# A change to a kernel

A Trainium2 kernel in raw Bass. Each change is traced through the code before it is run; then its result is given, and at the end why.

## The inputs

From the reference program:

~~~python
D_MODEL = 1024
BATCH = 1
SEQ = 512
DEPTH = 2
CTX_LEN = 256
GRID_W = 64
POOL_WINDOWS = (2, 4, 8, 16)
POOL_GROUPS = len(POOL_WINDOWS)
POOL_GROUP_DIM = D_MODEL // 8
POOL_DIM = POOL_GROUPS * POOL_GROUP_DIM
MLA_HEADS = 8
QK_NOPE = 64
QK_ROPE = 32
V_DIM = 64
Q_LORA = D_MODEL // 4
KV_LORA = D_MODEL // 8
QK_DIM = QK_NOPE + QK_ROPE
KV_OFF = POOL_DIM + Q_LORA
MIX_IN = POOL_DIM + Q_LORA + KV_LORA + QK_ROPE
MIX_OUT = POOL_DIM + MLA_HEADS * V_DIM
ROPE_THETA = 10000.0
Q_BLOCK = 128
CONV_WIDTH = 31
N_EXPERTS = 16
EXPERT_FF = D_MODEL
CAPACITY_FACTOR = 2
EPS = 1e-6
N_EVEN = (DEPTH + 1) // 2
N_ODD = DEPTH // 2
kernel_name = "hybrid_pool_mla_conformer_ecmoe_dit"
_drawn_inputs = setup_inputs
def setup_inputs(seed: int = 0) -> dict:
    key = jax.random.key(seed)
    ks = jax.random.split(key, 32)
    nrm = lambda k, shape, s: jax.random.normal(k, shape, jnp.float32) * s
    D, L = D_MODEL, DEPTH
    return {
        "x": nrm(ks[0], (BATCH, SEQ, D), 1.0),
        "c": nrm(ks[1], (BATCH, D), 1.0),
        "ctx": nrm(ks[2], (BATCH, CTX_LEN, D), 1.0),
        "c_ctx": nrm(ks[3], (D,), 1.0),
        "ada_w": nrm(ks[4], (L, D, 6 * D), 0.5 * D ** -0.5),
        "ada_b": nrm(ks[5], (L, 6 * D), 0.02),
        "norm1_g": 1.0 + nrm(ks[6], (L, D), 0.02),
        "norm2_g": 1.0 + nrm(ks[7], (L, D), 0.02),
        "mix_w_in": nrm(ks[8], (N_EVEN, D, MIX_IN), D ** -0.5),
        "pool_w": nrm(ks[9], (N_EVEN, POOL_GROUPS, POOL_GROUP_DIM, POOL_GROUP_DIM), POOL_GROUP_DIM ** -0.5),
        "pool_scale": 1.0 + nrm(ks[10], (N_EVEN, POOL_DIM), 0.1),
        "q_norm_g": 1.0 + nrm(ks[11], (N_EVEN, Q_LORA), 0.02),
        "kv_norm_g": 1.0 + nrm(ks[12], (N_EVEN, KV_LORA), 0.02),
        "w_uq": nrm(ks[13], (N_EVEN, Q_LORA, MLA_HEADS * QK_DIM), Q_LORA ** -0.5),
        "w_ukv": nrm(ks[14], (N_EVEN, KV_LORA, MLA_HEADS * (QK_NOPE + V_DIM)), KV_LORA ** -0.5),
        "mix_w_out": nrm(ks[15], (N_EVEN, MIX_OUT, D), MIX_OUT ** -0.5),
        "conv_w_pw1": nrm(ks[16], (N_ODD, D, 2 * D), D ** -0.5),
        "conv_b_pw1": nrm(ks[17], (N_ODD, 2 * D), 0.02),
        "conv_w_dw": nrm(ks[18], (N_ODD, CONV_WIDTH, D), CONV_WIDTH ** -0.5),
        "conv_b_dw": nrm(ks[19], (N_ODD, D), 0.02),
        "conv_ln_g": 1.0 + nrm(ks[20], (N_ODD, D), 0.02),
        "conv_ln_b": nrm(ks[21], (N_ODD, D), 0.02),
        "conv_w_pw2": nrm(ks[22], (N_ODD, D, D), D ** -0.5),
        "conv_b_pw2": nrm(ks[23], (N_ODD, D), 0.02),
        "router_w": nrm(ks[24], (L, D, N_EXPERTS), D ** -0.5),
        "exp_wg": nrm(ks[25], (L, N_EXPERTS, D, EXPERT_FF), D ** -0.5),
        "exp_wu": nrm(ks[26], (L, N_EXPERTS, D, EXPERT_FF), D ** -0.5),
        "exp_wd": nrm(ks[27], (L, N_EXPERTS, EXPERT_FF, D), EXPERT_FF ** -0.5),
        "final_g": 1.0 + nrm(ks[28], (D,), 0.02),
    }
def setup_inputs(seed=0):
    import zlib
    import numpy as np
    out = dict(_drawn_inputs(seed))
    spreads = {}
    factors = {'ctx': 6.266,
     'c_ctx': 2.984,
     'norm1_g': 8.0,
     'norm2_g': 6.322,
     'q_norm_g': 8.0,
     'kv_norm_g': 8.0,
     'conv_b_pw1': 28.027,
     'conv_b_dw': 26.583,
     'conv_ln_g': 37.239,
     'conv_ln_b': 53.746,
     'conv_b_pw2': 28.82,
     'final_g': 7.479}
    for name, (base, spread) in spreads.items():
        noise = np.random.default_rng([zlib.crc32(name.encode()), seed]).standard_normal(out[name].shape)
        drawn = base * np.exp(spread * noise) if base else spread * noise
        out[name] = __import__('jax').numpy.asarray(drawn.astype(out[name].dtype))
    for name, factor in factors.items():
        out[name] = (out[name] * factor).astype(out[name].dtype)
    return out
~~~

## The kernel

This version passes the check below. Parts that the changes do not touch are left out, as marked.

~~~python
import concourse.bass as bass
import numpy as np
from concourse import mybir
from contextlib import ExitStack
D = 1024
N = 512
NCTX = 256
T = N // 128
CT = NCTX // 128
KT = T + CT
K8 = D // 128
HEADS = 8
# ... lines 13 to 15 left out
QK = NOPE + ROPE
# ... lines 17 to 29 left out
EXPERTS = 16
PAIRS = EXPERTS // 2
# ... lines 32 to 34 left out
SLOTS = 6
SLOT_WORDS = 4096
NB = 6
VEC_ROWS = 2 * K8 + 4 + 2 + 1
WINDOWS = ((0, 98), (98, 98), (196, 98), (294, 75), (369, 98), (467, 45))
# ... lines 40 to 42 left out
def window_tiles(w):
    first, size = WINDOWS[w]
# ... lines 45 to 58 left out
FREQS = 64
# ... lines 60 to 62 left out
def conv_tables():
# ... lines 64 to 69 left out
        last = np.cos(angle * ((at[:, None] * nyquist) % 128))
        return even, odd, last
    def packed(at):
        even, odd, last = waves(at)
        return even, np.where(freq == 0, last, odd)
    tab = np.zeros((128, TAB_WORDS))
    for i, (w, t) in enumerate(WINDOW_PARTS):
        first, size = WINDOWS[w]
# ... lines 78 to 111 left out
def product_and_route(kind):
    first = "V" if kind == "pw2" else "S"
    o = [(kind, (0, 0), "V"), (kind, (0, 1), "V")]
    if kind == "mix":
        o += conditioning(3)
    for t in range(1, T):
        o += [(kind, (t, 0), "V")]
        if t == 1:
            o += [("hT", (0, 0), first), ("shift", (), "V")]
        if t == T - 1:
            o += [("affT", (0,), "S")]
        o += [("hT", (t - 1, 1), "V")]
        if t == T - 1:
            o += conditioning(HOLES[kind == "pw2"])
        o += [("score", (t - 1,), "S"), ("hT", (t, 0), "S"), ("logit", (t - 1,), "V")]
        o += [(kind, (t, 1), "V")]
    o += [("hT", (T - 1, 1), "V"), ("score", (T - 1,), "S"), ("logit", (T - 1,), "V"), ("affT", (1,), "V")]
    return o + [("slotT", (), "V")]
def mix_items():
    return product_and_route("mix")
def conv_items():
    def pair(kind, i):
        return [(kind, (i, 0), "V"), (kind, (i, 1), "V")]
    def turn(t):
        return [("h1T", (t, 0), "V"), ("h1T", (t, 1), "S")]
    def swish(w):
        return [("lnT", (w, 0), "S"), ("lnT", (w, 1), "S")]
# ... lines 139 to 147 stand in the diff
        g, a = glu(t, 0)
        o += [g] + conditioning(MIDDLE[t - 1]) + pair("fwd", t - 1) + [a] + pair("inv", t - 1)
        g, a = glu(t, 1)
        o += [g, a] + swish(t - 1)
    g, a = glu(3, 0)
    o += [g] + conditioning(MIDDLE[2]) + pair("fwd", 2) + [a] + pair("inv", 2)
# ... lines 154 to 161 stand in the diff
PLACES = {(n >= IN_L1, kind, args): n for n, (kind, args, _) in enumerate(ITEMS)}
def place(layer, kind, *args):
    return PLACES[(layer == 1, kind, args)]
def banks():
    out, owner = {}, {}
    def take(n, bank):
        out[n] = bank, owner.get(bank)
        owner[bank] = n
    turn = list(range(NB + 1))
    for n, item in enumerate(L0):
        if item[:2] in FIRST_HALVES:
            turn.remove(2 + FIRST_HALVES[item[:2]])
        if item[0] == "zpool":
            take(n, 2 + item[1][0])
            turn.append(2 + item[1][0])
        elif item[:2] == ("xT", (K8 - 1,)):
            out[n] = 7, None
        else:
            take(n, turn[0])
            turn.append(turn.pop(0))
# ... lines 182 to 188 stand in the diff
    return BANKS[n]
def drains(engine, through):
    return sum(e == engine for _, _, e in ITEMS[:through + 1])
PLACED = SLOTS + 3
SPARE = {n: n % PLACED - SLOTS for n in range(12 * (PAIRS - 1)) if n % PLACED >= SLOTS}
LAST_SPARED = max(SPARE)
SPARE_WORK = 3
SPARE_ONCE = 5
# ... lines 197 to 202 stand in the diff
         + [("moe0", n) for n in range(12 * PAIRS) if n not in SPARED]
         + [("pw1", q) for q in range(4)] + [("mid", 0), ("mid", 1)] + [("pw2", 0), ("pw2", 1)]
         + [("hole", 2), ("hole", 3)]
         + [("moe1", n) for n in range(12 * PAIRS) if n not in SPARED])
GRANULE = {name: g for g, name in enumerate(ORDER)}
G_MIXIN, G_MIXOUT, G_PW1, G_PW2 = (GRANULE[(name, 0)] for name in ("mixin", "mixout", "pw1", "pw2"))
MOE_GRANULES = 12 * PAIRS
def by_quarters(j, q):
    return (j == 0 and q < 2) or j == PAIRS - 1
# ... lines 212 to 218 stand in the diff
        return place(0, "ada", i)
    if name == "pw1":
        return place(1, ("pwg", "pwa")[i % 2], T - 1, i // 2)
    return {"mixin": place(0, "zlat", T - 1), "mixout": place(0, "mix", T - 1, i),
            "pw2": place(1, "pw2", T - 1, i)}[name]
class Chain:
    def __init__(self, eng, sem):
        self.eng, self.sem, self.n = eng, sem, 0
    def __call__(self, ins):
        self.n += 1
        ins.then_inc(self.sem, 1)
        self.eng.wait_ge(self.sem, self.n)
def build(nc, x_in, c_in, ctx_in, cctx_in, ada_w, ada_b, norm1_g, norm2_g, mix_w_in, pool_w, pool_scale,
# ... lines 232 to 238 left out
    with stack:
        def sb(name, shape):
            return stack.enter_context(nc.sbuf_tensor(name, shape, fp32))
        def sem(name):
            return stack.enter_context(nc.semaphore(name))
        ring = sb("ring", [128, SLOTS, SLOT_WORDS])
        x = sb("x", [128, T, D])
        xn = sb("xn", [128, T, D])
        hT = sb("hT", [128, K8, N])
        ident = sb("ident", [128, 128])[:, :]
# ... lines 249 to 255 left out
        amp = sb("amp", [128, 2, 2, 2, K8])
# ... lines 257 to 262 left out
        g1_row = sb("g1_row", [128, D])
# ... lines 264 to 269 left out
        rstd = sb("rstd", [128, 22])
# ... lines 271 to 331 left out
        xsT = cut(K8, 128)
        hot = cut(N)
        y_rows = cut(D)
# ... lines 335 to 380 left out
        xs_rows = xn[:, 0, :]
# ... lines 382 to 384 left out
        PS = stack.enter_context(nc.psum_tensor("PS", [128, 8, N], fp32))
        first_bias_in = sem("first_bias_in")
        edges_in, pads_set, pooled = map(sem, ("edges_in", "pads_set", "pooled"))
        pool_rows_in, router_in, early_sum, mix_sum, mid_sum, hole_sum = map(
            sem, ("pool_rows_in", "router_in", "early_sum", "mix_sum", "mid_sum", "hole_sum"))
        cond_in, consts_in, params_in, small_in, attn_w_in = map(
            sem, ("cond_in", "consts_in", "params_in", "small_in", "attn_w_in"))
        x_arrived = [sem(f"x_arrived{t}") for t in range(T)]
        ctx_arrived = [sem(f"ctx_arrived{t}") for t in range(CT)]
        modulated_v, modulated_s = sem("modulated_v"), sem("modulated_s")
        slot_in = [sem(f"slot_in{q}") for q in range(SLOTS)]
        spare_in = [sem(f"spare_in{i}") for i in range(5)]
        moe_used = sem("moe_used")
        ones_set, cond_ready, filled, drained_v, drained_s = map(
            sem, ("ones_set", "cond_ready", "filled", "drained_v", "drained_s"))
        drained = {"V": drained_v, "S": drained_s}
        v_chain, p_chain = sem("v_chain"), sem("p_chain")
        ssq_ready, rstd_ready, xn_ready = map(sem, ("ssq_ready", "rstd_ready", "xn_ready"))
        cols_ready, gates_saved, g1_in, g2_in = map(sem, ("cols_ready", "gates_saved", "g1_in", "g2_in"))
        late_filled, late_rows, late_turned, late_summed, late_added, section_summed = map(
            sem, ("late_filled", "late_rows", "late_turned", "late_summed", "late_added", "section_summed"))
        lat_ssq_ready, lat_rstd_ready = sem("lat_ssq_ready"), sem("lat_rstd_ready")
        q_staged, k_staged, v_staged, q_projected, k_projected, q_nope_done, k_nope_done, q_rope_done = map(
            sem, ("q_staged", "k_staged", "v_staged", "q_projected", "k_projected", "q_nope_done", "k_nope_done",
                  "q_rope_done"))
        max_step, scores_ready, bias_ready, exp_done, recip_done, exp_scaled, pT_ready, pT_drained, o_ready, o_done = map(
            sem, ("max_step", "scores_ready", "bias_ready", "exp_done", "recip_done", "exp_scaled", "pT_ready",
                  "pT_drained", "o_ready", "o_done"))
        odd_keys_set = sem("odd_keys_set")
        aff_exp_done, aff_ready, slots_ready = map(sem, ("aff_exp_done", "aff_ready", "slots_ready"))
        shift_ready, ranked = sem("shift_ready"), sem("ranked")
# ... lines 416 to 421 stand in the diff
                  "scat_added"))
        tables_in, sig_done, ln_stats_done, ln_rstd_done, ln_ready, bias_in, bias_added = map(
            sem, ("tables_in", "sig_done", "ln_stats_done", "ln_rstd_done", "ln_ready", "bias_in", "bias_added"))
        final_in, out_ready, out_done = sem("final_in"), sem("out_ready"), sem("out_done")
        block = stack.enter_context(nc.Block())
        NORM = {("n1", 0): 0, "ctx": 4, ("n2", 0): 6, ("n1", 1): 10, ("n2", 1): 14, "final": 18}
# ... lines 428 to 433 left out
        def half_column(rows, k):
            at = D // 2 * (k // 4)
            return rows[:, at + k % 4:at + D // 2:4]
        def slot(g):
            return ring[:, g % SLOTS, :]
        @block.sync
        def _(sp):
            for t in range(T):
                sp.dma_start(x[:, t, :], x_in[0, t * 128:(t + 1) * 128, :]).then_inc(x_arrived[t], 16)
                if t == 0:
                    sp.dma_start(ident, small_tab[:, 0:128]).then_inc(consts_in, 16)
            def slot_free(g):
                before = g - SLOTS
                while ORDER[before][0] == "none":
                    before -= SLOTS
                if ORDER[before][0] == "moe0":
                    sp.wait_ge(moe_used, ORDER[before][1] + 1)
                elif ORDER[before][0] == "moe1":
                    sp.wait_ge(moe_used, MOE_GRANULES + ORDER[before][1] + 1)
                elif ORDER[before][0] == "late":
                    sp.wait_ge(late_filled, 2 * LATE)
                elif ORDER[before][0] == "mid":
                    sp.wait_ge(mid_sum, K8 * (len(MIDDLE) - 1) + K8 // 2 * (ORDER[before][1] + 1))
                elif ORDER[before][0] == "hole":
                    sp.wait_ge(hole_sum, K8 // 2 * (ORDER[before][1] + 1))
                elif ORDER[before] in (("ada", 4), ("ada", 5)):
                    sp.wait_ge(early_sum, K8 // 2 * (ORDER[before][1] - 3))
                elif ORDER[before] in (("ada", 6), ("ada", 7)):
                    sp.wait_ge(mix_sum, K8 // 2 * (ORDER[before][1] - 5))
                else:
                    sp.wait_ge(filled, last_use(before) + 1)
            def load(g, parts):
                if g >= SLOTS:
                    slot_free(g)
                for dst, src in parts:
                    sp.dma_start(dst, src).then_inc(slot_in[g % SLOTS], 16)
            def load_rows(g, section, b):
                l, at = divmod(section, SECTIONS // 2)
                rows = ada_w[l, :, :].rearrange("(p h k) n -> h p k n", h=2, k=4)
# ... lines 473 to 481 left out
            def load_router(l):
                rows = router_w[l, :, :].rearrange("(h p i) e -> h p i e", h=2, i=4)
# ... lines 484 to 523 left out
            for b in range(2):
                slot_free(G_LATE + b)
                sp.dma_start(late_slot(b), ada_blocks(0)[EARLY, b, :, :, :]).then_inc(slot_in[(G_LATE + b) % SLOTS], 16)
            def load_granule(l, j, q, dst, arrived):
# ... lines 528 to 533 left out
                rows = src[j, :, q % 2, q // 2 % 2, :]
                if not isinstance(dst, tuple):
                    sp.dma_start(dst, rows).then_inc(arrived, 16)
                    return
                width = 4 * D // len(dst)
                for i, part in enumerate(dst):
                    sp.dma_start(part, rows[:, i * width:(i + 1) * width]).then_inc(arrived, 16)
            def spare_free(l, i):
                if i in (0, 2, 3) and l == 0:
                    sp.wait_ge(o_done, HEADS)
                elif i == 0:
                    sp.wait_ge(drained_v, drains("V", place(1, "inv", len(WINDOWS) - 1, 1)))
                elif i == 1:
                    sp.wait_ge(filled, place(l, "score", T - 1) + 1)
                elif i in (2, 3):
                    sp.wait_ge(filled, place(1, "lnT", len(WINDOWS) - 1, 1) + 1)
                else:
# ... lines 551 to 560 stand in the diff
            def load_experts(l):
                for n in FIRST_LOADS[l]:
                    if n in (SPARE_WORK, SPARE_ONCE):
                        i = 3 + (n == SPARE_ONCE)
                        spare_free(l, i)
# ... lines 566 to 571 left out
                for n in range(len(FIRST_LOADS[l]), MOE_GRANULES):
                    if n == G2_BEFORE:
                        sp.wait_ge(moe_used, MOE_GRANULES * l + SPARE_ONCE + 1)
                        sp.wait_ge(gates_saved, 16 * (2 + 2 * l))
                        sp.dma_start(g2_row[:, :], gates_dram[l][1].unsqueeze(0).to_broadcast([128, D])).then_inc(g2_in, 16)
                    if n in SPARE:
                        sp.wait_ge(moe_used, MOE_GRANULES * l + n - PLACED + 1)
# ... lines 579 to 581 left out
            for i in range(1, LATE):
                l, at = divmod(EARLY + i, SECTIONS // 2)
                for b in range(2):
                    sp.wait_ge(late_filled, 2 * i + b - 1)
                    sp.dma_start(late_slot(b), ada_blocks(l)[at, b, :, :, :])\
                      .then_inc(slot_in[(G_LATE + b) % SLOTS], 16)
# ... lines 588 to 595 left out
            sp.wait_ge(moe_used, LAST_SPARED + 1)
# ... lines 597 to 606 left out
            def load_middle(i, b):
                rows = ada_w[1, :, :].rearrange("(p h k) n -> h p k n", h=2, k=4)
                at = (MIDDLE[i] - SECTIONS // 2) * D
                sp.dma_start(slot(G_MID + b).rearrange("p (k n) -> p k n", k=4), rows[b, :, :, at:at + D])\
                  .then_inc(slot_in[(G_MID + b) % SLOTS], 16)
# ... lines 612 to 637 left out
        def _(pe):
            def wait_granule(g):
                pe.wait_ge(slot_in[g % SLOTS], arrivals(g))
            def transpose(o, i, rows=128):
                return nc.tensor.transpose(o, i, ident[0:rows, 0:rows])
# ... lines 643 to 656 left out
            def pool_half(g):
                n = place(0, "zpool", g)
                bank, before = bank_of(n)
# ... lines 660 to 693 left out
            def window_back(w, h, p, bank):
                size = WINDOWS[w][1]
                rows = slice(FREQS * h, FREQS * (h + 1))
# ... lines 697 to 702 left out
            def fill(n):
                l = n >= IN_L1
                kind, args, _ = ITEMS[n]
                bank, before = bank_of(n)
# ... lines 707 to 786 left out
                elif kind in ("hT", "h1T"):
# ... lines 788 to 792 left out
                    rows = x if kind == "hT" else xn
# ... lines 794 to 842 left out
                    pe.wait_ge(drained_v, drains("V", place(1, "pwa", tiles[-1], 1)))
# ... lines 844 to 881 left out
            S = [PS[:, 2 * b:2 * b + 2, :].rearrange("p a b -> p (a b)") for b in range(2)]
# ... lines 883 to 910 left out
            def turn(h, qt):
                pe.wait_ge(exp_scaled, 4 * h + qt + 1)
                if not (isinstance(h, int) and h == 0 and qt == 0):
                    pe.wait_ge(pT_drained, 4 * h + qt)
                for k in range(KT):
                    last = transpose(PT[:, k * 128:(k + 1) * 128], exps[:, qt % 2, k * 128:(k + 1) * 128])
                last.then_inc(pT_ready, 1)
# ... lines 918 to 985 left out
            for n in range(len(L0), IN_L1):
                if ITEMS[n][0] == "score" and ITEMS[n][1][0] < T - 1:
                    first_part(n)
                fill(n)
            def turn_rows(l, j):
# ... lines 991 to 997 stand in the diff
                if 12 * j + q == SPARE_WORK:
                    pe.wait_ge(spare_in[3], 16 * (l + 1))
                    rows = spare_work
                elif 12 * j + q == SPARE_ONCE:
                    pe.wait_ge(spare_in[4], 16 * len(spare_once) * (l + 1))
                    return list(spare_once)
                elif 12 * j + q in SPARE:
                    i = SPARE[12 * j + q]
                    turns = sum(at == i for at in SPARE.values())
                    pe.wait_ge(spare_in[i], (16, 16, 32)[i] * (turns * l + (12 * j + q) // PLACED + 1))
                    if i == 2:
                        return [part[:, k * D:(k + 1) * D] for part in spare_parts for k in range(2)]
                    rows = spare[i]
                else:
                    n = GRANULE[(f"moe{l}", 12 * j + q)]
                    wait_granule(n)
                    rows = slot(n)
                return [rows[:, i * D:(i + 1) * D] for i in range(4)]
            def one_row(k, w, lhs, bank):
                for half in range(2):
                    for e in range(2):
                        last = nc.tensor.matmul(PS[64 * e:64 * e + 64, bank + half, :],
                                                lhs[:, k, 64 * e:64 * e + 64],
# ... lines 1021 to 1039 stand in the diff
                        if scattering is not None and kk % 2 and q + kk // 2 < 6:
                            scatter_part(scattering, q + kk // 2)
# ... lines 1042 to 1061 stand in the diff
                    pe.wait_ge(silu_done, 2 * g + 2)
                    turn_rows(l, j + 1)
                if not first:
                    scatter_part(g - 1, 6)
                for k in range(K8):
                    if k % 4 == 0:
                        pe.wait_ge(act_done, 2 * g + k // 4 + 1)
                    last = transpose(PS[:, 2 + k // 4, (k % 4) * 128:(k % 4 + 1) * 128], half_column(act, k))
                    if k % 4 == 3:
                        last.then_inc(aT_filled, 1)
                if not first:
# ... lines 1073 to 1084 stand in the diff
                for j in range(PAIRS):
# ... lines 1086 to 1092 stand in the diff
            drained_through(len(ITEMS) - 1)
            mixture(1)
# ... lines 1095 to 1100 stand in the diff
                act_e.wait_ge(xn_ready, NORM[("n2", l)] + t + 1)
                act_e.dma_start(xn_dram[l][t * 128:(t + 1) * 128, :], xn[:, t % 2, :]).then_inc(xn_saved[t % 2], 16)
            def save_gate(l, s):
                act_e.dma_start(channels(gates_dram[l][s // 3]), halves(cols[:, l, s, 0, :])).then_inc(gates_saved, 16)
            def load_gate(l, saved):
                act_e.wait_ge(gates_saved, 16 * saved)
                act_e.dma_start(g1_row[:, :], gates_dram[l][0].unsqueeze(0).to_broadcast([128, D])).then_inc(g1_in, 16)
            def drain(n):
# ... lines 1109 to 1111 left out
                if engine == "S":
                    act_e.wait_ge(filled, n + 1)
                    if drains("S", n - 1):
                        act_e.wait_ge(drained_s, drains("S", n - 1))
                if kind == "zlat":
                    t = args[0]
                    act_e.wait_ge(filled, n + 1)
# ... lines 1119 to 1142 left out
                if kind == "pwg":
# ... lines 1144 to 1146 left out
                    sc.activation(sig, sig, ACT.Sigmoid).then_inc(sig_done, 1)
# ... lines 1148 to 1214 left out
                elif kind == "lnT":
                    w, i = args
                    first, size = WINDOWS[w]
# ... lines 1218 to 1236 left out
            S = [PS[:, 2 * b:2 * b + 2, :].rearrange("p a b -> p (a b)") for b in range(2)]
            def queries(h):
# ... lines 1239 to 1241 left out
                sc.activation(qT[0:NOPE, :], PS[0:NOPE, 7, :], ACT.Copy).then_inc(q_nope_done, 1)
# ... lines 1243 to 1255 left out
            def late_rows_out(h, b):
                act_e.wait_ge(late_filled, 2 * h + b + 1)
                sc.activation(ada_rows[:, b, :], PS[:, 7, :], ACT.Copy).then_inc(late_rows, 1)
# ... lines 1259 to 1280 left out
            sc.activation(kT_odd[64:128, :], kT[64:128, :], ACT.Copy).then_inc(odd_keys_set, 1)
# ... lines 1282 to 1286 left out
                    load_gate(0, 1)
            output(HEADS // 2 - 1, 1)
            act_e.wait_ge(late_added, LATE)
            save_gate(0, 5)
            for n in range(len(L0), IN_L1):
# ... lines 1292 to 1301 stand in the diff
                act_e.wait_ge(moe_used, g * 12 + 4)
                for half in range(2):
                    sc.activation(act[:, half * N:(half + 1) * N], PS[:, half, :], ACT.Silu).then_inc(silu_done, 1)
                act_e.wait_ge(aT_filled, g * 2 + 2)
                sc.activation(actT[:, 4:8, :].rearrange("p a b -> p (a b)"), PS[:, 3, :], ACT.Copy)\
                  .then_inc(aT_drained_s, 1)
                if more:
                    gathered(l, g + 1)
            def mixture(l):
                gathered(l, PAIRS * l)
                with act_e.Fori(0, PAIRS - 1, 1) as j:
                    pair(l, j, True)
                pair(l, PAIRS - 1, False)
            mixture(0)
# ... lines 1316 to 1327 stand in the diff
            chain = Chain(dve, v_chain)
            def normalise(m, dst, src):
                dve.wait_ge(rstd_ready, m + 1)
                v.tensor_scalar(dst, src, rstd[:, m:m + 1], None, ALU.mult).then_inc(xn_ready, 1)
            def amplitude(l, norm, samples=1):
                for i in range(samples):
                    last = v.scalar_tensor_tensor(amp[:, l, norm, i, :], cols[:, l, 3 * norm + 1, i, :], 1.0,
                                                  ng[:, l, norm, :], ALU.add, ALU.mult)
                return last
# ... lines 1337 to 1363 left out
            def choose(l):
                dve.wait_ge(drained_s, drains("S", place(l, "affT", 0)))
# ... lines 1366 to 1382 left out
                far, take, to = far_token[0:EXPERTS, :], take_far[0:EXPERTS, :], token_row[0:EXPERTS, :]
# ... lines 1384 to 1431 left out
            def window_means(g):
# ... lines 1433 to 1441 left out
                while step < width:
                    length -= step
                    to = partial[:, (step.bit_length() + 1) % 2, 0:length]
# ... lines 1445 to 1475 left out
            def drain(n):
# ... lines 1477 to 1563 left out
                elif kind == "logit":
# ... lines 1565 to 1576 left out
                    normalise(m, xn[:, t % 2, :], x[:, t, :])
                    return
                elif kind == "slotT":
                    v.tensor_copy(token_at[:, :], B[:, 0:PAIRS])
                    v.tensor_copy(token_col, B[:, 0:PAIRS])
                    v.tensor_copy(gate_col, B[:, PAIRS:2 * PAIRS]).then_inc(drained_v, 1)
# ... lines 1583 to 1588 stand in the diff
                    u = xn[:, t, c * N:(c + 1) * N]
                    chain(v.tensor_tensor(u, B, pw1_rows[:, 0, c * N:(c + 1) * N], ALU.add))
                    dve.wait_ge(sig_done, 2 * t + c + 1)
                    last = v.tensor_tensor(u, u, ada_rows[:, c, :], ALU.mult)
                elif kind == "fwd":
                    w, p = args
                    if p == 0 and w:
                        dve.wait_ge(filled, place(1, "inv", w - 1, 1) + 1)
                    elif p == 0:
                        dve.wait_ge(drained_s, drains("S", place(1, "spec", 2)))
# ... lines 1599 to 1604 left out
                elif kind == "inv":
                    w, h = args
                    size = WINDOWS[w][1]
                    if w >= 2:
                        dve.wait_ge(filled, place(1, "lnT", w - 2, 1) + 1)
# ... lines 1610 to 1634 left out
            for n in range(len(L0)):
                drain(n)
# ... lines 1637 to 1640 left out
            S = [PS[:, 2 * b:2 * b + 2, :].rearrange("p a b -> p (a b)") for b in range(2)]
# ... lines 1642 to 1659 left out
            def head(h, first, more, late):
                for qt in range(T):
                    if late and qt == 3:
                        dve.wait_ge(late_turned, 2 * h + 1)
                        section_sum(h + EARLY, 0, PS[:, 7, :]).then_inc(late_summed, 1)
# ... lines 1665 to 1672 left out
                    if late and qt == 3:
                        dve.wait_ge(late_turned, 2 * h + 2)
                        section_sum(h + EARLY, 1, PS[:, 7, :]).then_inc(section_summed, 1)
# ... lines 1676 to 1696 left out
            dve.wait_ge(late_added, LATE)
            chain(amplitude(0, 1))
            for n in range(len(L0), IN_L1):
                drain(n)
                if ITEMS[n][:2] in HOLE_SUMMED:
# ... lines 1702 to 1710 stand in the diff
                    dve.wait_ge(scat_filled, g * 8 + i + 1)
# ... lines 1712 to 1723 stand in the diff
                    scattered(g - 1, range(6))
                dve.wait_ge(moe_used, g * 12 + 8)
                for half in range(2):
                    dve.wait_ge(silu_done, g * 2 + half + 1)
                    part = act[:, half * N:(half + 1) * N]
                    v.tensor_tensor(part, part, PS[:, 2 + half, :], ALU.mult).then_inc(act_done, 1)
                if not first:
                    scattered(g - 1, (6,))
                dve.wait_ge(aT_filled, g * 2 + 1)
                v.tensor_copy(actT[:, 0:4, :].rearrange("p a b -> p (a b)"), PS[:, 2, :]).then_inc(aT_drained_v, 1)
                if more:
                    gathered(l, g + 1)
                if not first:
                    scattered(g - 1, (7,))
                if first:
# ... lines 1739 to 1746 stand in the diff
                if not more:
                    scattered_last(l)
            def mixture(l):
                gathered(l, PAIRS * l)
                pair(l, 0, True, True)
                with dve.Fori(1, PAIRS - 1, 1) as j:
                    pair(l, j, False, True)
# ... lines 1754 to 1762 stand in the diff
                if ITEMS[n][:2] in HOLE_SUMMED:
                    hole_terms(1, *HOLE_SUMMED[ITEMS[n][:2]])
            dve.wait_ge(drained_v, drains("V", len(ITEMS) - 1))
            mixture(1)
            dve.wait_ge(final_in, 16)
# ... lines 1768 to 1774 stand in the diff
            p = nc.gpsimd
            chain = Chain(pool, p_chain)
            def reciprocal_root(m):
                pool.wait_ge(ssq_ready, m + 1)
                chain(p.tensor_scalar(ms[:, m:m + 1], ssq[:, m:m + 1], 1.0 / D, EPS, ALU.mult, ALU.add))
                p.tensor_tensor(rstd[:, m:m + 1], ms[:, m:m + 1], minus_half[:, :], ALU.pow).then_inc(rstd_ready, 1)
# ... lines 1781 to 1783 left out
            pool.wait_ge(filled, place(0, "cT", K8 // 2 - 1) + 1)
# ... lines 1785 to 1796 left out
            def stage_queries(h):
# ... lines 1798 to 1800 left out
                for half in range(2):
                    for axis in range(2):
                        to = QK + axis * 16 + half * 8
# ... lines 1804 to 1864 left out
def tables():
# ... lines 1866 to 1872 left out
    inv = (1.0 / (10000.0 ** (np.arange(0, 16, 2, dtype=np.float32) / 16))).astype(np.float32)
# ... lines 1874 to 1899 left out
    arrays, args = {}, []
# ... lines 1901 to 1907 left out
~~~

## The check

Each version is built for the chip and then run in the instruction-level simulator with its race detector on. The run must end, and the outputs must be finite and agree with the reference within bounds. A version can fail by a data race, a semaphore race, a deadlock, NaN or inf, wrong values, a read of memory that it has not written, or a refusal by the build. The simulator fills memory that was never written with NaN and refuses most reads of bytes that still belong to an earlier tile. The race detector takes semaphore waits and drains, with what follows from them, as order. Queue order serves between TensorE's matmuls and transposes, except in the row-tile case below; on another engine it does not order a compute instruction's write after an earlier compute instruction's read, whatever the distance. It also counts as data races, when nothing orders them, two engines on one PSUM bank and 32-partition quadrant, reads included; two matmuls from different row tiles of one tiling mode into one bank and quadrant; and two Pool instructions in which different Q7 cores both read or both write the same 16 partitions, the cores being counted from each operand's start partition. A wait on an engine's compute instruction covers its earlier compute instructions. Most reads of SBUF or PSUM bytes last written under another tensor's name are refused, padding included.

## Change 1, to the kernel above

~~~diff
--- before.py
+++ after.py
@@ -139,9 +139,9 @@
     def glu(t, n):
         return ("pwg", (t, n), "V"), ("pwa", (t, n), "V")
     spec = [("spec", (i,), "S") for i in range(3)]
-    o = turn(0) + spec
+    o = turn(0)
     g, a = glu(0, 0)
-    o += [g] + turn(1) + [a] + turn(2)
+    o += [g] + spec + turn(1) + [a] + turn(2)
     g, a = glu(0, 1)
     o += [g, a] + turn(3)
     for t in (1, 2):
@@ -154,8 +154,9 @@
     g, a = glu(3, 1)
     o += [g] + pair("fwd", 3) + swish(2) + [a] + pair("inv", 3) + pair("fwd", 4)
     o += [("pw2", (0, 0), "V")] + swish(3) + pair("inv", 4) + pair("fwd", 5)
-    o += [("pw2", (0, 1), "V")] + pair("inv", 5) + swish(4) + [("pw2", (1, 0), "V")] + swish(5)
-    return o + product_and_route("pw2")[3:]
+    o += [("pw2", (0, 1), "V")] + pair("inv", 5) + swish(4) + [("pw2", (1, 0), "V")]
+    route = product_and_route("pw2")[3:]
+    return o + route[:3] + swish(5) + route[3:]
 L0, MIX, CONV = l0_items(), mix_items(), conv_items()
 ITEMS = L0 + MIX + CONV
 IN_L1 = len(L0) + len(MIX)
@@ -182,7 +183,7 @@
     for start, end in ((len(L0), IN_L1), (IN_L1, len(ITEMS))):
         owner.clear()
         for i, n in enumerate(range(start, end)):
-            take(n, i % (NB + 1))
+            take(n, (i + (4 if start == IN_L1 else 0)) % (NB + 1))
     return out
 BANKS = banks()
 def bank_of(n):
@@ -197,6 +198,7 @@
 SPARED = (*SPARE, SPARE_WORK, SPARE_ONCE)
 FIRST_LOADS = ((2, 4, 6, 3, 8, 9, 10, 0, 1, 7, 5), (0, 1, 6, 3, 8, 9, 10, 2, 4, 7, 5))
 G2_BEFORE = 15
+SPLIT = 11
 ORDER = ([("ada", b) for b in range(4)] + [("mixin", 0), ("mixin", 1)]
          + [("ada", b) for b in range(4, 2 * EARLY)] + [("late", 0), ("late", 1), ("mixout", 0), ("mixout", 1)]
          + [("none", 0), ("none", 1), ("hole", 0), ("hole", 1)]
@@ -212,7 +214,8 @@
 G_LATE, G_MID = (GRANULE[(name, 0)] for name in ("late", "mid"))
 def arrivals(g):
     turns = {"late": LATE, "mid": len(MIDDLE), "pw1": 2, "none": 0}
-    return 16 * sum(turns.get(ORDER[n][0], 1) for n in range(g % SLOTS, g + 1, SLOTS))
+    turns.update({("moe0", SPLIT): 2, ("moe1", SPLIT): 2})
+    return 16 * sum(turns.get(ORDER[n], turns.get(ORDER[n][0], 1)) for n in range(g % SLOTS, g + 1, SLOTS))
 def last_use(g):
     name, i = ORDER[g]
     if name == "ada":
@@ -416,6 +419,8 @@
         xn_saved = [sem("xn_saved_even"), sem("xn_saved_odd")]
         iota_set, hot_built, xs_filled, xs_drained_v, xs_drained_s = map(
             sem, ("iota_set", "hot_built", "xs_filled", "xs_drained_v", "xs_drained_s"))
+        first_xs_v, first_xs_s, first_rows_used, last_half_done = map(
+            sem, ("first_xs_v", "first_xs_s", "first_rows_used", "last_half_done"))
         rows_in = sem("rows_in")
         silu_done, act_done, aT_filled, aT_drained_v, aT_drained_s, y_done, scat_filled, scat_added = map(
             sem, ("silu_done", "act_done", "aT_filled", "aT_drained_v", "aT_drained_s", "y_done", "scat_filled",
@@ -551,10 +556,23 @@
                     for saved in xn_saved:
                         sp.wait_ge(saved, 8 * T * (l + 1))
                     sp.wait_ge(drained_v, drains("V", place(l, "sel", HOLES[l], 1)))
-                    sp.wait_ge(rows_in, 16 * (PAIRS * l + 1))
             def load_spare(l, n, i):
                 load_granule(l, n // 12, n % 12, (*spare, spare_parts, spare_work, spare_once)[i], spare_in[i])
+            def load_split(l):
+                g = GRANULE[(f"moe{l}", SPLIT)]
+                rows = exp_split(l).rearrange("p (i n) -> p i n", i=4)
+                to = slot(g).rearrange("p (i n) -> p i n", i=4)
+                sp.wait_ge(first_rows_used, l + 1)
+                sp.dma_start(to[:, 0::2, :], rows[:, 0::2, :]).then_inc(slot_in[g % SLOTS], 16)
+                slot_free(g)
+                sp.dma_start(to[:, 1::2, :], rows[:, 1::2, :]).then_inc(slot_in[g % SLOTS], 16)
+            def exp_split(l):
+                w = (exp_wg, exp_wu, exp_wd)[SPLIT // 4]
+                return w[l, :, :, :].rearrange("(g e) (h p i) n -> g p e h (i n)", e=2, h=2, i=4)[0, :, SPLIT % 2, SPLIT // 2 % 2, :]
             def load_slot(l, n):
+                if n == SPLIT:
+                    load_split(l)
+                    return
                 g = GRANULE[(f"moe{l}", n)]
                 slot_free(g)
                 load_granule(l, n // 12, n % 12, slot(g), slot_in[g % SLOTS])
@@ -991,7 +1009,7 @@
                 g = j + PAIRS * l
                 pe.wait_ge(rows_in, 16 * (PAIRS * l + j + 1))
                 for k in range(K8):
-                    last = transpose(PS[:, k // 4, (k % 4) * 128:(k % 4 + 1) * 128], half_column(xs_rows, k))
+                    last = transpose(PS[:, k // 4 + (0 if j else 4), (k % 4) * 128:(k % 4 + 1) * 128], half_column(xs_rows, k))
                     if k % 4 == 3:
                         last.then_inc(xs_filled, 1)
             def arrived(l, j, q):
@@ -1021,19 +1039,52 @@
                                                 w[e][:, half * N:(half + 1) * N],
                                                 start=k == 0, stop=k == K8 - 1)
                 return last
+            def first_rows_in(l, k):
+                if k < 3:
+                    pe.wait_ge(first_xs_v, 3 * l + k + 1)
+                elif k == 3:
+                    pe.wait_ge(xs_drained_v, PAIRS * l + 1)
+                elif k < 7:
+                    pe.wait_ge(first_xs_s, 3 * l + k - 3)
+                else:
+                    pe.wait_ge(xs_drained_s, PAIRS * l + 1)
+            def last_rows(w, lhs, bank):
+                for half in range(2):
+                    for kk in range(2):
+                        for e in range(2):
+                            last = nc.tensor.matmul(PS[64 * e:64 * e + 64, bank + half, :],
+                                                    lhs[:, 6 + kk, 64 * e:64 * e + 64],
+                                                    w[2 * e + kk][:, half * N:(half + 1) * N],
+                                                    start=False, stop=kk == 1)
+                    last.then_inc(moe_used if half else last_half_done, 1)
+            def keep_rows(i):
+                nc.tensor.matmul(PS[:, i, :], ident, x[:, 2 + i // 2, (i % 2) * N:(i % 2 + 1) * N], start=True, stop=False)
             def half_products(l, j, q0, lhs, bank, scattering=None):
                 for q in range(q0, q0 + 4, 2):
                     if by_quarters(j, q):
                         for i in range(2):
                             w = arrived(l, j, q + i)
+                            if j == PAIRS - 1 and q + i == 11:
+                                last_rows(w, lhs, bank)
+                                continue
                             for kk in range(2):
+                                if j == 0 and q0 == 0:
+                                    first_rows_in(l, 2 * (q - q0 + i) + kk)
                                 last = one_row(2 * (q - q0 + i) + kk, (w[kk], w[2 + kk]), lhs, bank)
+                                if (j, q + i, kk) == (0, 0, 0):
+                                    last.then_inc(first_rows_used, 1)
                             last.then_inc(moe_used, 1)
+                            if l == 1 and j == PAIRS - 1 and q0 == 8:
+                                keep_rows(q + i - 8)
+                                if q + i == 10:
+                                    keep_rows(3)
                             if scattering is not None and q + i < 6:
                                 scatter_part(scattering, q + i)
                         continue
                     w = arrived(l, j, q), arrived(l, j, q + 1)
                     for kk in range(4):
+                        if j == 0 and q0 == 0:
+                            first_rows_in(l, 2 * (q - q0) + kk)
                         last = one_row(2 * (q - q0) + kk, (w[0][kk], w[1][kk]), lhs, bank)
                         if kk == 3:
                             last.then_inc(moe_used, 2)
@@ -1042,20 +1093,20 @@
             def scatter_part(g, i):
                 if i == 0:
                     pe.wait_ge(hot_built, g + 1)
-                    pe.wait_ge(y_done, 2 * g + 2)
-                if i >= 2:
+                if i < 2:
+                    pe.wait_ge(y_done, 2 * g + i + 1)
+                kept = g == 2 * PAIRS - 1 and i >= 4
+                if i >= 2 and not kept:
                     pe.wait_ge(scat_added, g * 8 + i - 1)
-                nc.tensor.matmul(PS[:, 6 + i % 2, :], hot[:, (i // 2) * 128:(i // 2 + 1) * 128],
-                                 y_rows[:, (i % 2) * N:(i % 2 + 1) * N], start=True, stop=True)\
+                nc.tensor.matmul(PS[:, i - 4 if kept else 6 + i % 2, :], hot[:, (i // 2) * 128:(i // 2 + 1) * 128],
+                                 y_rows[:, (i % 2) * N:(i % 2 + 1) * N], start=not kept, stop=True)\
                   .then_inc(scat_filled, 1)
-            def scatter(g):
-                for i in range(2 * T):
-                    scatter_part(g, i)
             def pair(l, j):
                 g = j + PAIRS * l
                 first, last_pair = j == 0, j == PAIRS - 1
-                pe.wait_ge(xs_drained_v, g + 1)
-                pe.wait_ge(xs_drained_s, g + 1)
+                if not first:
+                    pe.wait_ge(xs_drained_v, g + 1)
+                    pe.wait_ge(xs_drained_s, g + 1)
                 half_products(l, j, 0, xsT, 0, None if first else g - 1)
                 half_products(l, j, 4, xsT, 2, None if first else g - 1)
                 if not last_pair:
@@ -1073,12 +1124,19 @@
                     scatter_part(g - 1, 7)
                 pe.wait_ge(aT_drained_v, g + 1)
                 pe.wait_ge(aT_drained_s, g + 1)
+                if last_pair:
+                    pe.wait_ge(scat_added, g * 8)
                 half_products(l, j, 8, actT, 4)
-                if not first:
+                if not first and not last_pair:
                     pe.wait_ge(scat_added, g * 8)
                 if last_pair:
-                    scatter(g)
-                    pe.wait_ge(scat_added, g * 8 + 8)
+                    for i in range(2 * T):
+                        if l == 0 and i == 6:
+                            fill(IN_L1)
+                            fill(IN_L1 + 1)
+                        scatter_part(g, i)
+                    if l == 0:
+                        pe.wait_ge(scat_added, g * 8 + 8)
             def mixture(l):
                 keep_warm(3)
                 turn_rows(l, 0)
@@ -1086,7 +1144,7 @@
                     pair(l, j)
             drained_through(IN_L1 - 1)
             mixture(0)
-            for n in range(IN_L1, len(ITEMS)):
+            for n in range(IN_L1 + 2, len(ITEMS)):
                 if ITEMS[n][0] == "score" and ITEMS[n][1][0] < T - 1:
                     first_part(n)
                 fill(n)
@@ -1095,6 +1153,8 @@
         @block.scalar
         def _(act_e):
             sc = nc.scalar
+            def kept_tile(t):
+                return PS[:, 2 * t - 4:2 * t - 2, :].rearrange("p a b -> p (a b)")
             def square(m, source, junk):
                 sc.activation(junk, source, ACT.Square, accum_out=ssq[:, m:m + 1]).then_inc(ssq_ready, 1)
             def save_rows(l, t):
@@ -1292,10 +1352,13 @@
                 drain(n)
             def gathered(l, g):
                 act_e.wait_ge(xs_filled, g * 2 + 2)
+                bank = 5 if isinstance(g, int) and g == PAIRS * l else 1
                 for i in range(4):
                     k = 4 + i
-                    last = sc.activation(xsT[:, k, :], PS[:, 1, i * 128:(i + 1) * 128], ACT.Identity,
+                    last = sc.activation(xsT[:, k, :], PS[:, bank, i * 128:(i + 1) * 128], ACT.Identity,
                                          bias=cols[:, l, 3, 0, k:k + 1], scale=amp[:, l, 1, 0, k:k + 1])
+                    if isinstance(g, int) and g == PAIRS * l and i < 3:
+                        last.then_inc(first_xs_s, 1)
                 last.then_inc(xs_drained_s, 1)
             def pair(l, j, more):
                 g = j + PAIRS * l
@@ -1316,12 +1379,17 @@
             for t in range(T):
                 act_e.wait_ge(scat_added, 8 * PAIRS - 8 + 2 * t + 2)
                 square(NORM[("n1", 1)] + t, x[:, t, :], xn[:, t, :])
-            for n in range(IN_L1, len(ITEMS)):
+                if t == 1:
+                    drain(IN_L1 + 1)
+            for n in range(IN_L1 + 2, len(ITEMS)):
                 drain(n)
             mixture(1)
             for t in range(T):
-                act_e.wait_ge(scat_added, 16 * PAIRS - 8 + 2 * t + 2)
-                square(NORM["final"] + t, x[:, t, :], xn[:, t, :])
+                if t < 2:
+                    act_e.wait_ge(scat_added, 16 * PAIRS - 8 + 2 * t + 2)
+                else:
+                    act_e.wait_ge(scat_filled, 16 * PAIRS - 8 + 2 * t + 2)
+                square(NORM["final"] + t, x[:, t, :] if t < 2 else kept_tile(t), xn[:, t, :])
         @block.vector
         def _(dve):
             v = nc.vector
@@ -1583,6 +1651,8 @@
                     return
                 elif kind == "pwg":
                     t, c = args
+                    if args == (0, 0):
+                        dve.wait_ge(filled, place(1, "spec", 2) + 1)
                     last = v.tensor_tensor(ada_rows[:, c, :], B, pw1_rows[:, 1, c * N:(c + 1) * N], ALU.add)
                 elif kind == "pwa":
                     t, c = args
@@ -1702,9 +1772,12 @@
                     hole_terms(0, *HOLE_SUMMED[ITEMS[n][:2]])
             def gathered(l, g):
                 dve.wait_ge(xs_filled, g * 2 + 1)
+                bank = 4 if isinstance(g, int) and g == PAIRS * l else 0
                 for k in range(4):
-                    last = v.tensor_scalar(xsT[:, k, :], PS[:, 0, k * 128:(k + 1) * 128], amp[:, l, 1, 0, k:k + 1],
+                    last = v.tensor_scalar(xsT[:, k, :], PS[:, bank, k * 128:(k + 1) * 128], amp[:, l, 1, 0, k:k + 1],
                                            cols[:, l, 3, 0, k:k + 1], ALU.mult, ALU.add)
+                    if isinstance(g, int) and g == PAIRS * l and k < 3:
+                        last.then_inc(first_xs_v, 1)
                 last.then_inc(xs_drained_v, 1)
             def scattered(g, parts):
                 for i in parts:
@@ -1712,12 +1785,20 @@
                     part = x[:, i // 2, (i % 2) * N:(i % 2 + 1) * N]
                     v.tensor_tensor(part, part, PS[:, 6 + i % 2, :], ALU.add).then_inc(scat_added, 1)
             def scattered_last(l):
-                for t in range(T):
-                    scattered(PAIRS * l + PAIRS - 1, (2 * t, 2 * t + 1))
-                    if l == 0 and t == 0:
-                        amplitude(1, 0).then_inc(cols_ready, 1)
-                    elif l == 0:
-                        normalise(NORM[("n1", 1)] + t - 1, xn[:, t - 1, :], x[:, t - 1, :])
+                g = PAIRS * l + PAIRS - 1
+                if l:
+                    scattered(g, range(4))
+                    return
+                scattered(g, (0, 1))
+                amplitude(1, 0).then_inc(cols_ready, 1)
+                scattered(g, (2, 3))
+                normalise(NORM[("n1", 1)], xn[:, 0, :], x[:, 0, :])
+                scattered(g, (4, 5))
+                dve.wait_ge(cols_ready, 1)
+                drain(IN_L1)
+                scattered(g, (6, 7))
+                for t in range(1, T):
+                    normalise(NORM[("n1", 1)] + t, xn[:, t, :], x[:, t, :])
             def pair(l, j, first, more):
                 g = j + PAIRS * l
                 if not first:
@@ -1739,8 +1820,11 @@
                     dve.wait_ge(iota_set, l + 1)
                     dve.wait_ge(g2_in, 16 * (l + 1))
                 v.tensor_scalar(hot, token_iota, token_col[:, bass.ds(j, 1)], None, ALU.is_equal).then_inc(hot_built, 1)
-                dve.wait_ge(moe_used, g * 12 + 12)
                 for half in range(2):
+                    if more or half:
+                        dve.wait_ge(moe_used, g * 12 + 12)
+                    else:
+                        dve.wait_ge(last_half_done, l + 1)
                     v.scalar_tensor_tensor(y_rows[:, half * N:(half + 1) * N], PS[:, 4 + half, :],
                                            gate_col[:, bass.ds(j, 1)], g2_row[:, half * N:(half + 1) * N],
                                            ALU.mult, ALU.mult).then_inc(y_done, 1)
@@ -1754,9 +1838,7 @@
                 pair(l, PAIRS - 1, False, False)
             dve.wait_ge(drained_v, drains("V", IN_L1 - 1))
             mixture(0)
-            dve.wait_ge(cols_ready, 1)
-            normalise(NORM[("n1", 1)] + T - 1, xn[:, T - 1, :], x[:, T - 1, :])
-            for n in range(IN_L1, len(ITEMS)):
+            for n in range(IN_L1 + 1, len(ITEMS)):
                 drain(n)
                 if ITEMS[n][:2] in MID_SUMMED:
                     middle_terms(*MID_SUMMED[ITEMS[n][:2]])
@@ -1768,7 +1850,8 @@
             for t in range(T):
                 m = NORM["final"] + t
                 dve.wait_ge(rstd_ready, m + 1)
-                v.scalar_tensor_tensor(xn[:, t, :], x[:, t, :], rstd[:, m:m + 1], g1_row[:, :], ALU.mult, ALU.mult)\
+                rows = x[:, t, :] if t < 2 else PS[:, 2 * t - 4:2 * t - 2, :].rearrange("p a b -> p (a b)")
+                v.scalar_tensor_tensor(xn[:, t, :], rows, rstd[:, m:m + 1], g1_row[:, :], ALU.mult, ALU.mult)\
                  .then_inc(out_ready, 1)
         @block.gpsimd
         def _(pool):
~~~

### Trace

1. Hunks in order.
 - `conv_items`: `spec` moves behind `pwg(0,0)`; `swish(5)` moves behind `hT(0,0)`, shift, `hT(0,1)`.
 - `banks`: layer-1 items start at bank 4.
 - `SPLIT = 11`; `arrivals` counts two DMAs for it.
 - New semaphores: `first_xs_v`, `first_xs_s`, `first_rows_used`, `last_half_done`.
 - SP: one `rows_in` wait removed; `load_split` added.
 - PE: first `turn_rows` into banks 4, 5; `first_rows_in`, `last_rows`, `keep_rows`; scatter waits changed; two fills inside `mixture(0)`.
 - ACT: bank 5 for the first gather, `kept_tile`, early `drain(IN_L1 + 1)`.
 - DVE: bank 4 for the first gather, a `spec` wait, new `scattered_last`, split y wait, last rows read from PSUM.

2. Layer-1 banks. Indices 0 to 7 are h1T(0,0), h1T(0,1), pwg(0,0), spec 0, 1, 2, h1T(1,0), h1T(1,1), giving banks 4, 5, 6, 0, 1, 2, 3, 4. The first seven have no owner, so the mixture must have released them. Banks 4 and 5 were last read by the y products, and `scatter_part` waits `y_done` 2g+1 and 2g+2 before the fills at i == 6. Bank 6 is covered by `if l == 0: pe.wait_ge(scat_added, g * 8 + 8)`. Banks 0 to 3 were released by `act_done` and the aT drains.

3. Does the forward wait `dve.wait_ge(filled, place(1, "spec", 2) + 1)` in pwg(0,0) close a cycle? PE fills spec 0 to 2 into unowned banks, and no printed line makes those fills need pwg's drain. ACT runs the pwg sigmoid before draining spec; that sigmoid needs DVE, and DVE needs only PE. The first later fill with pwg as owner is index 9, after spec. `fwd` still waits for spec 2's drain. No cycle in the printed lines; the body of the spec fill is left out.

4. Moved `swish(5)`. Window 5 is rows 467 to 511, in tile 3. `pw2(3,*)` comes after it, and `pw2(1,1)` needs no row of that window. `spare_free` for spares 2 and 3 follows `place(1, "lnT", 5, 1)`, so that wait moves with the item. PE fills and each engine's drains keep one common order.

5. Split load. Spared granules are 3, 5 and those below 84 with n % 9 >= 6. The ring list therefore begins 0, 1, 2, 4, 9, 10, 11, so granule 11 is six behind granule 0: the same slot. Granule 0 is by quarters: kk = 0 reads `w[0]`, `w[2]`; kk = 1 reads `w[1]`, `w[3]`. `first_rows_used` rises on the last kk = 0 matmul, and a TensorE completion covers its earlier matmuls; then `to[:, 0::2, :]` is loaded. `slot_free` waits `moe_used` 1 (97 in layer 1) before the odd rows. In pair 0, `by_quarters(0, 11)` is false, so granule 11 takes the expert/half form: 11//4 = 2 is `exp_wd`, e = 1, h = 1. `arrivals` adds 32, the full sum, so one DMA's partial increments cannot meet the wait.

6. Does SP block before PE can raise `first_rows_used`? `FIRST_LOADS` has eleven entries and contains 0; 11 is the first of the later loop. PE needs granule 0 and the gathered rows, neither of which waits on 11.

7. Removed `sp.wait_ge(rows_in, 16 * (PAIRS * l + 1))`. It stood before the load of spare_once (granule 5). Left are the `xn_saved` waits (two 16s per parity and layer, matching 8·T) and the `sel` drain. Which buffers `spare_once` names is left out. The G2 load's wait on `SPARE_ONCE + 1` suggests `g2_row` is one, and `xn_saved` suggests a tile of xn. If a part were scratch of `choose`, this would be a race; nothing printed says so. It stays open.

8. First gather. PE writes bank 4 for k = 0 to 3 and bank 5 for 4 to 7; DVE and ACT choose 4 and 5 only for integer g == PAIRS·l, and g + 1 falls back to 0 and 1, as PE does for j > 0. In the products k runs 0 to 3 by quarters, then 4 to 7. Thresholds in layer 1 are 4, 5, 6 and then `xs_drained_v` 9; DVE has raised 3 + 3 by then. ACT's are the same. Products write banks 0, 1 while the gathers read 4, 5, so no bank is shared.

9. `last_rows`. Granule 11 supplies k = 6 + kk with `w[2 * e + kk]`, the same pairing as `(w[kk], w[2 + kk])`. Half 0 raises `last_half_done`, half 1 `moe_used` once. DVE then reads bank 4 while PE writes bank 5. `y_rows` half 0 was last read by `scatter_part(g - 1, 6)`, earlier on PE and covered by that wait.

10. Kept rows. `keep_rows` 0 to 3 write banks 0 to 3 from x tiles 2 and 3. x must hold pair 14's sums: `if last_pair: pe.wait_ge(scat_added, g * 8)` now precedes the products. DVE reaches `scattered(g - 1, (7,))` before its y wait, so there is no deadlock. The banks' readers are covered by silu, act and aT waits. No other matmul enters banks 0 to 3 before parts 4 to 7 accumulate with `start=False`, so the PSUM written-bits rule in the Trainium skill gives the sum. Part 4 uses hot tile 2 on bank 0, part 7 tile 3 on bank 3; `kept_tile` agrees.

11. Final norm. DVE adds only parts 0 to 3, so `scat_added` ends at 124. ACT waits 122 and 124 on it, then `scat_filled` 126 and 128, all reachable. DVE reads the kept banks only after `rstd_ready`, which follows ACT's square; ACT on banks 2, 3 and DVE on 0, 1 do not meet. DVE has one PSUM tensor input, legal. A wait on 128 in the hidden output code cannot be checked.

12. Early h1T. DVE adds (0,1), (2,3), normalises tile 0 (ACT square at 58, then Pool), adds (4,5), then waits in `drain(IN_L1)`. PE has filled parts 0 to 5; the fill needs tile 0's xn, already issued. Scatter 6 waits for part 4, already added. ACT drains item 1 after tile 1's square; tile 3's square comes later. No cycle.

13. Does the h1T drain overwrite live bytes of hT? `spare_free` case 1 waits for the last `score`, which suggests spare 1 is hT. `SPARE` stops below 84, with spare 1 last at n = 79, before the last pair; the drain's `filled` wait covers that. amp is ordered by `cols_ready` on DVE, and for ACT through tile 0's `xn_ready`, after amplitude on DVE. Where `cut` takes hot and y_rows is left out; with spare 1 filling all 4096 words of hT during the mixture, they cannot lie there.

14. Weighing. Every printed count, bank and slot agrees. The riskiest new access is the drain into hT during the scatter, closed by `SPARE`'s range and the `filled` wait; the removed `rows_in` wait is the leftover risk. The forecast is a pass.

Verdict before the run: it passes the check (chance of passing: 74 in 100).

### Result

The version passed the check. It also gave the right result on a Trainium2 chip.

## Why change 1 passed

A near version failed with a data race:

~~~text
PsumBankConflict: PSUM bank conflict (core 0): PE WRITE(PS) and the earlier DVE READ(PS) both use PSUM bank 0, partitions 0-31, and nothing orders them: the earlier instruction is DVE instruction #392 and engine PE is only synchronized with DVE instructions through #389.
[cut]
~~~

From that version to this one:

~~~diff
--- before.py
+++ after.py
@@ -1010,5 +1010,5 @@
                 pe.wait_ge(rows_in, 16 * (PAIRS * l + j + 1))
                 for k in range(K8):
-                    last = transpose(PS[:, k // 4, (k % 4) * 128:(k % 4 + 1) * 128], half_column(xs_rows, k))
+                    last = transpose(PS[:, k // 4 + (0 if j else 4), (k % 4) * 128:(k % 4 + 1) * 128], half_column(xs_rows, k))
                     if k % 4 == 3:
                         last.then_inc(xs_filled, 1)
@@ -1353,7 +1353,8 @@
             def gathered(l, g):
                 act_e.wait_ge(xs_filled, g * 2 + 2)
+                bank = 5 if isinstance(g, int) and g == PAIRS * l else 1
                 for i in range(4):
                     k = 4 + i
-                    last = sc.activation(xsT[:, k, :], PS[:, 1, i * 128:(i + 1) * 128], ACT.Identity,
+                    last = sc.activation(xsT[:, k, :], PS[:, bank, i * 128:(i + 1) * 128], ACT.Identity,
                                          bias=cols[:, l, 3, 0, k:k + 1], scale=amp[:, l, 1, 0, k:k + 1])
                     if isinstance(g, int) and g == PAIRS * l and i < 3:
@@ -1651,4 +1652,6 @@
                 elif kind == "pwg":
                     t, c = args
+                    if args == (0, 0):
+                        dve.wait_ge(filled, place(1, "spec", 2) + 1)
                     last = v.tensor_tensor(ada_rows[:, c, :], B, pw1_rows[:, 1, c * N:(c + 1) * N], ALU.add)
                 elif kind == "pwa":
@@ -1770,6 +1773,7 @@
             def gathered(l, g):
                 dve.wait_ge(xs_filled, g * 2 + 1)
+                bank = 4 if isinstance(g, int) and g == PAIRS * l else 0
                 for k in range(4):
-                    last = v.tensor_scalar(xsT[:, k, :], PS[:, 0, k * 128:(k + 1) * 128], amp[:, l, 1, 0, k:k + 1],
+                    last = v.tensor_scalar(xsT[:, k, :], PS[:, bank, k * 128:(k + 1) * 128], amp[:, l, 1, 0, k:k + 1],
                                            cols[:, l, 3, 0, k:k + 1], ALU.mult, ALU.add)
                     if isinstance(g, int) and g == PAIRS * l and k < 3:
~~~

The easiest place to break was the first gather of each layer. `first_rows_in` lets PE start the products after one copy: k = 0 waits only for `first_xs_v` at 3·l + 1, while three DVE copies and the ACT copies may still be reading the transposed rows. `one_row` writes banks 0 and 1 for that k. Here the rows lie elsewhere: `turn_rows` uses `k // 4 + (0 if j else 4)`, DVE reads bank 4 and ACT bank 5 when `g == PAIRS * l`.

The near version kept those rows in banks 0 and 1 with the same early start. Its message names a PE write to bank 0, a DVE read #392, and order only through #389. The likely pair is the k = 0 product against the fourth copy: #389 would be the copy that raised `first_xs_v`, and 389 + 3 = 392. The message does not name the source lines.

The deciding rule is in the message and in the Trainium skill's PSUM page: two engines may not be in one bank and quadrant unordered, whatever the bytes. For j > 0 the rows stay in banks 0 and 1, protected by PE's full waits on `xs_drained_v` and `xs_drained_s`.

The trace in hindsight. The forecast was right. Step 8 decided it: products in banks 0 and 1, first gathers in 4 and 5, with thresholds 4, 5, 6 and then 9 in layer 1. Step 14 ranked the drain into hT as the riskiest access, whereas the near run broke at the place step 8 had closed. Steps 7, 11 and 13 rested partly on left-out lines: what `spare_once` covers, a possible wait on 128 in the output code, and spare 1 being hT. The pass shows that the removed `rows_in` wait brings no race the detector sees and that the run ends. Step 3 tested the new `spec` wait only for a cycle, not for what it protects.

To carry over. When a wait for a whole gather is split so that matmuls start after its first copy, check that the matmuls write other PSUM banks than the ones the remaining copies still read.
